# A change to a kernel

A Trainium2 kernel in Tile. Each change is traced through the code before it is run; then its result is given, and at the end why.

## The inputs

From the reference program:

~~~python
D_MODEL = 2048
BATCH = 1
SEQ = 256
DEPTH = 1
GRID_W = 64
D_ATTN = D_MODEL // 2
HEAD_DIM = 128
N_ATTN_HEADS = D_ATTN // HEAD_DIM
WIN_R = 8
WIN_C = 16
D_REC = D_MODEL - D_ATTN
REC_BLOCKS = 8
REC_BLOCK_W = D_REC // REC_BLOCKS
CONV_W = 4
C_RG = 8.0
D_IN_PROJ = 3 * D_ATTN + 2 * D_REC
D_FF = -(-8 * D_MODEL // (3 * 256)) * 256
D_PLE = 256
EPS = 1e-6
NEG_INF = -1e9
kernel_name = "hymba_natten_rglru_sandwich_encoder"
_drawn_inputs = setup_inputs
def setup_inputs(seed: int = 0) -> dict:
    key = jax.random.key(seed)
    ks = jax.random.split(key, 32)
    f32 = jnp.float32
    def nrm(k, shape, scale):
        return jax.random.normal(k, shape, f32) * scale
    def gain(k, n):
        return 1.0 + 0.02 * jax.random.normal(k, (DEPTH, n), f32)
    u = jax.random.uniform(ks[10], (DEPTH, 2, D_REC), f32, minval=0.9, maxval=0.999)
    a0 = u ** (1.0 / C_RG)
    lam = jnp.log(a0) - jnp.log1p(-a0)
    return {
        "x": nrm(ks[0], (BATCH, SEQ, D_MODEL), 1.0),
        "p": nrm(ks[1], (DEPTH, BATCH, SEQ, D_PLE), 1.0),
        "g_mix_pre": gain(ks[2], D_MODEL),
        "w_in": nrm(ks[3], (DEPTH, D_MODEL, D_IN_PROJ), D_MODEL ** -0.5),
        "rpb": nrm(ks[4], (DEPTH, N_ATTN_HEADS, 2 * WIN_R - 1, 2 * WIN_C - 1), 0.02),
        "conv_w": nrm(ks[5], (DEPTH, CONV_W, D_REC), CONV_W ** -0.5),
        "conv_b": nrm(ks[6], (DEPTH, D_REC), 0.01),
        "w_rg_a": nrm(ks[7], (DEPTH, 2, REC_BLOCKS, REC_BLOCK_W, REC_BLOCK_W), REC_BLOCK_W ** -0.5),
        "b_rg_a": nrm(ks[8], (DEPTH, 2, D_REC), 0.01),
        "w_rg_i": nrm(ks[9], (DEPTH, 2, REC_BLOCKS, REC_BLOCK_W, REC_BLOCK_W), REC_BLOCK_W ** -0.5),
        "b_rg_i": nrm(ks[11], (DEPTH, 2, D_REC), 0.01),
        "lam": lam,
        "g_attn_out": gain(ks[12], D_ATTN),
        "g_rec_out": gain(ks[13], D_REC),
        "w_out": nrm(ks[14], (DEPTH, D_ATTN + D_REC, D_MODEL), (D_ATTN + D_REC) ** -0.5),
        "g_mix_post": gain(ks[15], D_MODEL),
        "g_ffn_pre": gain(ks[16], D_MODEL),
        "w_ffn_gate": nrm(ks[17], (DEPTH, D_MODEL, D_FF), D_MODEL ** -0.5),
        "w_ffn_up": nrm(ks[18], (DEPTH, D_MODEL, D_FF), D_MODEL ** -0.5),
        "w_ffn_down": nrm(ks[19], (DEPTH, D_FF, D_MODEL), D_FF ** -0.5),
        "g_ffn_post": gain(ks[20], D_MODEL),
        "g_ple_pre": gain(ks[21], D_MODEL),
        "w_ple_gate": nrm(ks[22], (DEPTH, D_MODEL, D_MODEL), D_MODEL ** -0.5),
        "w_ple_proj": nrm(ks[23], (DEPTH, D_PLE, D_MODEL), D_PLE ** -0.5),
        "g_ple_post": gain(ks[24], D_MODEL),
    }
def setup_inputs(seed=0):
    import zlib
    import numpy as np
    out = dict(_drawn_inputs(seed))
    spreads = {}
    factors = {'rpb': 5.932,
     'b_rg_a': 31.33,
     'b_rg_i': 8.0,
     'g_attn_out': 17.079,
     'g_rec_out': 16.081,
     'g_mix_post': 3.761,
     'g_ffn_pre': 3.951,
     'g_ffn_post': 19.011,
     'g_ple_pre': 32.015,
     'g_ple_post': 25.097}
    for name, (base, spread) in spreads.items():
        noise = np.random.default_rng([zlib.crc32(name.encode()), seed]).standard_normal(out[name].shape)
        drawn = base * np.exp(spread * noise) if base else spread * noise
        out[name] = __import__('jax').numpy.asarray(drawn.astype(out[name].dtype))
    for name, factor in factors.items():
        out[name] = (out[name] * factor).astype(out[name].dtype)
    return out
~~~

## The kernel

This version passes the check below. Parts that the changes do not touch are left out, as marked.

~~~python
from contextlib import ExitStack
import numpy as np
import concourse.bass as bass
import concourse.tile as tile
from concourse import mybir
from concourse._compat import with_exitstack
from concourse.masks import make_identity
F32 = mybir.dt.float32
F32R = mybir.dt.float32r
AF = mybir.ActivationFunctionType
ALU = mybir.AluOpType
AX = mybir.AxisListType
P = 128
S = 256
NT = S // P
D = 2048
KD = D // P
DA = 1024
H = 8
DR = 1024
NB = 8
DFF = 5632
DP = 256
N = 512
# ... lines 25 to 30 left out
SCALE = 128 ** -0.5
# ... lines 32 to 39 left out
    VEC_COLS[_n] = (_at, _w)
    _at += _w
NVEC = _at
# ... lines 43 to 56 stand in the diff
        self.free = {k: [0.0] * n for k, n in slots.items()}
# ... lines 58 to 69 stand in the diff
            except StopIteration:
                self.tasks.remove(task)
# ... lines 72 to 77 stand in the diff
        if isinstance(task.op, Event):
# ... lines 79 to 84 stand in the diff
        s = max(self.clk[eng], task.ready)
        if take:
            if not self.free[take]:
                return None
            s = max(s, min(self.free[take]))
        if tables and self.tables not in tables:
            s += self.TABLE
        return s
    def _best(self, idle):
        best = None
        for task in list(self.tasks):
# ... lines 96 to 107 stand in the diff
            self.free[take].remove(min(self.free[take]))
        if tables and self.tables not in tables:
# ... lines 110 to 123 stand in the diff
        while event.t is None:
            b = self._best(True)
            assert b is not None, [(t.gen.__name__, t.op) for t in self.tasks]
            self._run(*b)
        return event.t
    def main(self, cost, *after):
        t = max([self.clk["pe"]] + [self.reach(e) for e in after])
        self.clk["pe"] = max(t, self.clk["pe"]) + cost
COPY = None
EXP, SIG, SQRT, GELU, SILU = ("e",), ("s",), ("q",), ("g",), ("u",)
TANH = ("e", "s")
def act(n, tables=COPY, take=None, give=None):
    return ("act", 0.15 + 0.00082 * n, tables, take, give)
def dve(n, take=None, give=None):
    return ("dve", 0.08 + 0.00104 * n, None, take, give)
def pe(cost, take=None, give=None):
    return ("pe", cost, None, take, give)
def dma(kb, take=None):
    return ("dma", kb / 340.0, None, take, None)
@with_exitstack
def layer(ctx: ExitStack, tc: tile.TileContext, a: dict, out: bass.AP):
    nc = tc.nc
    const = ctx.enter_context(tc.tile_pool(name="const", bufs=1))
    wp = ctx.enter_context(tc.tile_pool(name="wp", bufs=W_BUFS))
    at = ctx.enter_context(tc.tile_pool(name="at", bufs=1))
    ps = ctx.enter_context(tc.tile_pool(name="ps", bufs=4, space=bass.MemoryType.PSUM))
    plan = Plan(wr=R_BUFS, w=W_BUFS, sm=SM_BUFS, ev=1, mid=2, bt=2)
# ... lines 151 to 153 left out
        return ps.tile([P, 2, S], F32, tag="sm", name=name, bufs=SM_BUFS)
    def raw_tile():
        return wp.tile([P, 2, N], F32, tag="wr", name="wr", bufs=R_BUFS)
# ... lines 157 to 162 left out
    eps = const.tile([P, 1], F32, name="eps")
    nc.gpsimd.memset(eps, EPS)
    def col(name, i):
        c = VEC_COLS[name][0] + i
        return vec[:, c : c + 1]
# ... lines 168 to 170 left out
    def split(hi, lo, src, n, give=None):
        yield act(n)
        nc.scalar.copy(hi, src)
        yield dve(n, give=give)
        nc.vector.tensor_tensor(out=lo, in0=src, in1=f32(hi), op=ALU.subtract)
    def gained_split(hi, lo, src, g, give=None):
        yield act(S)
        nc.scalar.activation(hi, src, AF.Copy, scale=g)
        yield dve(S, give=give)
# ... lines 180 to 183 left out
        yield pe(0.44, take="sm")
        tr = bank("tr")
# ... lines 186 to 191 left out
    def mm3(o, lh, ll, rh, rl, start, stop):
        nc.tensor.matmul(o, lh, rh, start=start, stop=False)
        nc.tensor.matmul(o, lh, rl, start=False, stop=False)
        nc.tensor.matmul(o, ll, rh, start=False, stop=stop)
    def rstd_of(ss, n, dst, tmp):
        yield act(ss.shape[-1], SQRT)
        nc.scalar.activation(tmp, ss, AF.Sqrt, bias=eps, scale=1.0 / n)
        yield dve(ss.shape[-1])
        nc.vector.reciprocal(dst, tmp)
    def done(event):
        event.t = plan.now
    def hT_pair(n):
        return (
            at.tile([P, KD, S], F32R, tag="hT_hi", name=f"{n}_hi"),
            at.tile([P, KD, S], F32R, tag="hT_lo", name=f"{n}_lo"),
        )
    def big(i, n, dt=F32R):
        return at.tile([P, 8, S], dt, tag=f"big{i}", name=n)
    class Act:
        def __init__(self, pairs):
            self.at = {}
            self.ev = [Event() for _ in range(pairs)]
        def blocks(self, hi, lo, base, n, first=0):
            for i in range(n):
                self.at[base + i] = (hi[:, first + i, :], lo[:, first + i, :])
    class Chunk:
        def __init__(self, post, before=None):
            self.post, self.before, self.accs, self.free = post, before, None, Event()
    tiles = []
    segs = []
    def seg(chunk, w, n0, lhs, ks, first=True, last=True, after=None):
        s = (chunk, lhs, ks, first, last, after, len(tiles))
        for k, _ in ks:
            tiles.append((w, k, n0))
        segs.append(s)
    raws, his, los = {}, {}, {}
    ev_raw, ev_hi, ev_lo = {}, {}, {}
    extra_loads = {}
    big_w = {}
    def load_stream():
        for i, (w, k, n0) in enumerate(tiles):
# ... lines 233 to 235 left out
            yield dma(512, take="wr")
            raws[i] = raw_tile()
            nc.sync.dma_start(
# ... lines 239 to 246 stand in the diff
                yield act(2 * N)
                his[i], los[i] = big_w[i][0](), big_w[i][1]()
            else:
                yield act(2 * N, take="w")
                his[i] = wp.tile([P, 2, N], F32R, tag="wh", name="wh")
                los[i] = wp.tile([P, 2, N], F32R, tag="wl", name="wl")
            nc.scalar.copy(his[i], raws[i])
# ... lines 254 to 259 stand in the diff
                out=los[i], in0=raws.pop(i), in1=f32(his[i]), op=ALU.subtract
# ... lines 261 to 269 stand in the diff
                st, sp = start and j == 0, stop and j == 1
# ... lines 271 to 276 stand in the diff
            plan.reach(opened[-2].free)
        opened.append(chunk)
        chunk.accs = [ps.tile([P, N], F32, tag="acc", name=f"acc{t}") for t in range(NT)]
    def run_seg(s):
        chunk, lhs, ks, first, last, after, i0 = s
        if after:
            after()
        if first:
# ... lines 285 to 298 stand in the diff
            plan.add(chunk.post(chunk), plan.clk["pe"] + plan.SEM)
            plan.run()
# ... lines 301 to 314 stand in the diff
                xs[k], a["xT"][2 * k * P : (2 * k + 2) * P, :].rearrange("(k p) s -> p k s", p=P)
# ... lines 316 to 332 stand in the diff
                yield from gained_split(
                    hT_hi[:, b, :], hT_lo[:, b, :], xs[k][:, j, :], col("g_mix_pre", b)
                )
            done(hT.ev[k])
# ... lines 337 to 348 stand in the diff
    ev_c8 = Event()
    def decay():
        lam = cols("lam")
        la = [const.tile([P, 16], F32, name=f"la{i}") for i in range(4)]
# ... lines 353 to 385 left out
        yield dve(16)
        nc.vector.tensor_scalar(out=c8, in0=c8, scalar1=C_RG, scalar2=None, op0=ALU.mult)
        done(ev_c8)
# ... lines 389 to 398 stand in the diff
        nc.gpsimd.memset(xp[:, :, 0:2], 0.0)
        nc.gpsimd.memset(xp[:, :, S + 2 : S + 4], 0.0)
        t1["xp"] = xp
        for n in ("xc",):
            t1[n] = p1.tile([P, 2, S], F32, name=n)
        for n in ("xch", "xcl"):
            t1[n] = p1.tile([P, 2, S], F32R, name=n)
        for n in ("r", "ig", "av", "th"):
            t1[n] = p1.tile([P, 2, 2, S], F32, name=n)
        for n in ("gh", "gl"):
            t1[n] = p1.tile([P, 8, P], F32R, name=n)
        for n in ("qh", "ql", "kh", "kl"):
            t1[n] = p1.tile([P, HB, S], F32R, name=n)
# ... lines 412 to 428 stand in the diff
        for t in range(NT):
            yield act(N, tables, take="ev" if t == 0 else None)
            if e is None:
# ... lines 432 to 435 left out
    ev_rec = [Event() for _ in range(5)]
    def xr_post(hf):
        def post(ch):
            e = yield from evac(ch, AF.Copy, COPY)
            if hf:
                yield ev_rec[hf]
            xp = t1["xp"]
            for b in range(0, HB, 2):
                tr = yield from transposed(e, b)
                if b == 2:
                    plan.free["ev"].append(plan.now)
                yield act(2 * S, give="sm")
                nc.scalar.copy(xp[:, b : b + 2, 2 : S + 2], tr)
            for u in range(2):
                yield from rec_unit(hf * HB + 2 * u, xp[:, 2 * u : 2 * u + 2, :])
            done(ev_rec[hf + 1])
        return post
    def load_gates(b0, raw, here):
        yield dma(512)
        for z in range(2):
            for i, wn in enumerate(("w_rg_a", "w_rg_i")):
                nc.sync.dma_start(
# ... lines 458 to 468 stand in the diff
        for b in range(2):
            for j in range(4):
                w = col("conv_w", j * 8 + b0 + b)
# ... lines 472 to 477 left out
                else:
                    nc.vector.scalar_tensor_tensor(
                        out=xc[:, b, :], in0=xp[:, b, j : j + S], scalar=w, in1=xc[:, b, :],
                        op0=ALU.mult, op1=ALU.add,
# ... lines 482 to 488 stand in the diff
                yield pe(0.66, take="sm")
                pg[z] = bank("pg")
                for c in range(2):
# ... lines 492 to 494 left out
            for z in range(2):
                for c in range(2):
                    yield act(S, SIG, give="sm" if c else None)
# ... lines 498 to 503 stand in the diff
                for c in range(2):
                    w = z * 8 + b0 + c
                    yield act(S, tab)
# ... lines 507 to 543 stand in the diff
        nc.tensor.matmul(pb[:, 0, :], ones, ss, start=True, stop=True)
        rb = const.tile([P, S], F32, name=f"rb_{name}")
        yield act(S, SQRT, give="sm")
        nc.scalar.activation(rb, pb[:, 0, :], AF.Sqrt, bias=eps, scale=1.0 / DA)
# ... lines 548 to 559 stand in the diff
                    plan.free["ev"].append(plan.now)
# ... lines 561 to 611 stand in the diff
    def load_biases():
        for h in range(H):
            yield dma(256, take="bt")
# ... lines 615 to 625 stand in the diff
                sl = slice(t * P, (t + 1) * P)
# ... lines 627 to 633 stand in the diff
            nc.vector.tensor_reduce(
                out=st[:, 0, :], in_=pr, op=ALU.max, axis=AX.X, negate=True
            )
            for t in range(NT):
                yield act(S, EXP)
                nc.scalar.activation(
                    pr[:, t, :], pr[:, t, :], AF.Exp, bias=st[:, 0, t : t + 1],
                    accum_out=st[:, 1, t : t + 1],
# ... lines 642 to 644 left out
            for t in range(NT):
                yield dve(S // 2)
                nc.vector.tensor_scalar(
# ... lines 648 to 658 stand in the diff
            if g:
                yield ev_att[0]
            for t in range(NT):
                r = rstd_x[:, t : t + 1]
                yield act(N)
                nc.scalar.activation(vh[:, t, :], ch.accs[t], AF.Copy, scale=r)
            for t in range(NT):
                r = rstd_x[:, t : t + 1]
                yield dve(N)
                nc.vector.scalar_tensor_tensor(
                    out=vl[:, t, :], in0=ch.accs[t], scalar=r, in1=f32(vh[:, t, :]),
# ... lines 670 to 689 stand in the diff
            nc.vector.tensor_scalar(
                out=attnT[:, h, :], in0=po[:, 0, :], scalar1=col("g_attn_out", h), scalar2=None,
                op0=ALU.mult,
            )
            yield act(S, give="sm")
# ... lines 695 to 714 stand in the diff
                out=attnT[:, sl, :], in0=attnT[:, sl, :],
                in1=ra[:, None, :].to_broadcast([P, 2, S]), op=ALU.mult,
            )
            yield from split(at_hi[:, sl, :], at_lo[:, sl, :], attnT[:, sl, :], 2 * S)
            done(mixT.ev[b // 2])
    O_Q, O_K, O_V, O_X, O_G = 0, DA, 2 * DA, 3 * DA, 3 * DA + DR
    KS = [(k, k) for k in range(0, KD, 2)]
# ... lines 722 to 734 stand in the diff
            plan.reach(e)
        p1_ctx.close()
        rs = ctx.enter_context(tc.tile_pool(name="rs", bufs=1))
        t2["pool"] = rs
        for n in ("h", "mg", "ple"):
            t2[n] = rs.tile([P, NT, D], F32, name=n)
        t2["pTh"] = rs.tile([P, 2, S], F32R, name="pTh")
# ... lines 742 to 746 left out
    ev_gain = {}
    def load_gain(n):
        yield dma(1024)
        g = t2["pool"].tile([P, D], F32, tag="gain", name=f"gain_{n}")
        nc.sync.dma_start(g, a[n].to_broadcast([P, D]))
        t2["gain"] = g
    def load_p2():
# ... lines 754 to 764 stand in the diff
    class Sub:
        def __init__(self, name, gain, gname):
            self.name, self.gname = name, gname
            self.ss = const.tile([P, NT, 4], F32, name=f"ss_{name}")
            self.chunks = [Event() for _ in range(4)]
            ev_gain[name] = Event()
            self.gain = gain
# ... lines 772 to 778 stand in the diff
                    yield dve(N)
                    nc.vector.tensor_tensor(out=mg[:, t, sl], in0=src, in1=mg[:, t, sl], op=ALU.add)
                    src = mg[:, t, sl]
                yield act(N)
                junk = rs.tile([P, N], F32, tag="junk", name="junk", bufs=2)
# ... lines 784 to 794 stand in the diff
    def next_norm(sub, nxt, rstd, ev_rstd, g_next):
        for e in sub.chunks:
            yield e
# ... lines 798 to 800 left out
        tot, rt, ro = small(f"tot_{n}"), small(f"rt_{n}"), small(f"ro_{n}")
        yield dve(64)
        nc.vector.tensor_reduce(out=tot, in_=sub.ss, op=ALU.add, axis=AX.X)
        yield from rstd_of(tot, D, ro, rt)
        yield ev_h
# ... lines 806 to 812 stand in the diff
                nc.vector.scalar_tensor_tensor(
                    out=h[:, t, sl], in0=mg[:, t, sl], scalar=ro[:, t : t + 1], in1=h[:, t, sl],
# ... lines 815 to 821 stand in the diff
                yield act(N)
                junk = t2["pool"].tile([P, N], F32, tag="junk", name="junk", bufs=2)
                nc.scalar.activation(junk, h[:, t, sl], AF.Square, accum_out=ssh[:, t, c : c + 1])
        tot, rt = small(f"toth_{n}"), small(f"rth_{n}")
# ... lines 826 to 833 left out
        sl = slice(c * N, (c + 1) * N)
# ... lines 835 to 852 left out
    mix = Sub("mix", "g_mix_post", "g_ffn_pre")
    hF = Act(KD // 2)
    rstd_f, ev_rf = small("rstd_f"), Event()
    def sub_post(sub, c, add=False, after=None):
        def post(ch):
            yield from sub.chunk(c, ch, add)
            if c == 3:
                plan.add(after(), plan.now)
        return post
    def after_mix():
# ... lines 863 to 875 stand in the diff
    hP = Act(KD // 2)
    rstd_p, ev_rp = small("rstd_p"), Event()
    es = {}
    def gate_post(f):
        def post(ch):
# ... lines 881 to 912 left out
        def __init__(self, name):
            super().__init__(KD // 2)
            self.name, self.halves = name, {}
# ... lines 916 to 939 left out
    for part, (f0, f1) in enumerate(parts):
# ... lines 941 to 945 left out
        for c in range(4):
            last = part == len(parts) - 1
            post = sub_post(ffn, c, True, after_ffn) if last else down_post(part, c)
            seg(Chunk(post), "w_ffn_down", c * N, mid,
                [(f0 * 4 + k, k) for k in range(0, (f1 - f0) * 4, 2)])
# ... lines 951 to 962 stand in the diff
        junk = rs.tile([P, N], F32, tag="junk", name="junk", bufs=2)
        nc.scalar.activation(junk, e, AF.Square, accum_out=ple.ss[:, t, c : c + 1])
        yield dve(N)
        nc.vector.tensor_tensor(out=t2["mg"][:, t, sl], in0=e, in1=t2["gain"][:, sl], op=ALU.mult)
    def gated_post(c):
        def post(ch):
            yield ev_rp
            yield ev_gain["ple"]
            for t in range(NT):
                yield from ple_piece(c, ch, t)
            done(ch.free)
# ... lines 974 to 984 stand in the diff
            yield dve(N)
            nc.vector.scalar_tensor_tensor(
                out=h[:, t, sl], in0=mg[:, t, sl], scalar=ro, in1=h[:, t, sl],
# ... lines 988 to 991 left out
    last = Chunk(None)
    for c in range(3):
        seg(Chunk(gated_post(c)), "w_ple_gate", c * N, hP, KS)
    seg(last, "w_ple_gate", 3 * N, hP, KS)
# ... lines 996 to 1001 stand in the diff
            i = 2 * (n // 2) + part
            if i not in bw:
                bw[i] = big(i, f"bw{i}").rearrange("p (w k m) s -> p w k (m s)", w=2, k=2)
            return bw[i][:, n % 2, :, :]
        return f
    ev_big = Event()
# ... lines 1008 to 1021 stand in the diff
        open_chunk(chunk)
# ... lines 1023 to 1031 stand in the diff
            plan.reach(e)
    assert not plan.tasks, [t.op for t in plan.tasks]
def kernel(**inputs):
# ... lines 1035 to 1072 left out
~~~

## The check

Each version is built for the chip and then run in the instruction-level simulator with its race detector on. The run must end, and the outputs must be finite and agree with the reference within bounds. A version can fail by a data race, a semaphore race, a deadlock, NaN or inf, wrong values, a read of memory that it has not written, or a refusal by the build. The simulator fills memory that was never written with NaN and refuses most reads of bytes that still belong to an earlier tile. Tile gives a tile its slot at its first write; tiles of one tag take their slots in the order in which the code first writes them, while other ready work may be reordered; a deadlock over slots is found when the kernel is built. The race detector takes semaphore waits and drains, with what follows from them, as order. Queue order serves between TensorE's matmuls and transposes, except in the row-tile case below; on another engine it does not order a compute instruction's write after an earlier compute instruction's read, whatever the distance. It also counts as data races, when nothing orders them, two engines on one PSUM bank and 32-partition quadrant, reads included; two matmuls from different row tiles of one tiling mode into one bank and quadrant; and two Pool instructions in which different Q7 cores both read or both write the same 16 partitions, the cores being counted from each operand's start partition. A wait on an engine's compute instruction covers its earlier compute instructions. Most reads of SBUF or PSUM bytes last written under another tensor's name are refused, padding included.

## Change 1, to the kernel above

~~~diff
--- before.py
+++ after.py
@@ -43,14 +43,16 @@
 W_BUFS = 4
 R_BUFS = 4
 SM_BUFS = 4
+LATE = 0.8
 class Event:
     t = None
 class Task:
-    def __init__(self, gen, ready):
-        self.gen, self.ready, self.op = gen, ready, None
+    def __init__(self, gen, ready, late):
+        self.gen, self.ready, self.sure, self.late, self.op = gen, ready, ready, late, None
 class Plan:
     SEM = 0.15
     TABLE = 1.3
+    LATENCY = 2.0
     MARGIN = 0.4
     def __init__(self, **slots):
         self.clk = {"act": 0.0, "dve": 0.0, "pe": 0.0, "dma": 0.0}
@@ -58,12 +60,12 @@
         self.tables = None
         self.tasks = []
         self.now = 0.0
-    def add(self, gen, ready=0.0):
-        t = Task(gen, ready)
+    def add(self, gen, ready=0.0, late=0.0):
+        t = Task(gen, ready, late)
         self.tasks.append(t)
         self._next(t)
-    def _next(self, task):
-        self.now = task.ready
+    def _next(self, task, now=None):
+        self.now = task.ready if now is None else now
         while True:
             try:
                 task.op = next(task.gen)
@@ -72,6 +74,7 @@
                 return
             if isinstance(task.op, Event) and task.op.t is not None:
                 task.ready = self.now = max(task.ready, task.op.t)
+                task.sure = max(task.sure, task.op.t)
                 continue
             return
     def _start(self, task):
@@ -79,6 +82,7 @@
             if task.op.t is None:
                 return None
             task.ready = max(task.ready, task.op.t)
+            task.sure = max(task.sure, task.op.t)
             self._next(task)
             return self._start(task) if task in self.tasks else None
         eng, _, tables, take, _ = task.op
@@ -96,12 +100,16 @@
             s = self._start(task)
             if s is None:
                 continue
-            if task.op[0] == "pe" and not idle and s + self.MARGIN > self.clk["pe"] + 1e-9:
-                if max(task.ready, 0.0) + self.MARGIN > self.clk["pe"]:
+            if not idle:
+                if task.op[0] == "pe":
+                    if task.sure + self.MARGIN > self.clk["pe"] or s > self.clk["pe"]:
+                        continue
+                elif s >= self.clk["pe"]:
                     continue
-            if best is None or s < best[0] - 0.05:
-                best = (s, task)
-        return best
+            late = task.late() if callable(task.late) else task.late
+            if best is None or s + late < best[0] - 0.05:
+                best = (s + late, s, task)
+        return best and best[1:]
     def _run(self, s, task):
         eng, cost, tables, take, give = task.op
         if take:
@@ -110,14 +118,17 @@
             self.tables = tables[0]
         end = s + cost
         self.clk[eng] = end
-        task.ready = end + (2.0 if eng == "dma" else self.SEM)
+        task.ready = s if eng == "dma" else end + self.SEM
+        task.sure = end - self.MARGIN if eng == "pe" else task.ready
+        if eng == "pe" and not give:
+            task.ready = end
         if give:
             self.free[give].append(task.ready)
-        self._next(task)
+        self._next(task, end + self.LATENCY if eng == "dma" else None)
     def run(self):
         while True:
             b = self._best(False)
-            if b is None or b[0] >= self.clk["pe"]:
+            if b is None:
                 return
             self._run(*b)
     def reach(self, event):
@@ -239,8 +250,12 @@
                 raws[i], a[w][k * P : (k + 2) * P, n0 : n0 + N].rearrange("(k p) n -> p k n", p=P)
             )
             done(ev_raw[i])
+    at_hi, at_lo, at_pe = [0], [0], [0]
+    def lateness(at):
+        return LATE if at[0] - at_pe[0] >= 2 else -LATE
     def hi_stream():
         for i in range(len(tiles)):
+            at_hi[0] = i
             yield ev_raw[i]
             if i in big_w:
                 yield big_w[i][2]
@@ -254,6 +269,7 @@
             done(ev_hi[i])
     def lo_stream():
         for i in range(len(tiles)):
+            at_lo[0] = i
             yield ev_hi[i]
             yield dve(2 * N, give="wr")
             nc.vector.tensor_tensor(
@@ -261,9 +277,10 @@
             )
             done(ev_lo[i])
     MM = 0.216
-    def products(i, kx, lhs, accs, ts, start, stop):
-        wh, wl = his[i], los[i]
+    def products(i, kx, lhs, accs, ts, start, stop, *after):
         for j in range(2):
+            plan.main(6 * MM * len(ts) / NT, ev_lo[i], lhs.ev[kx // 2], *after)
+            wh, wl = his[i], los[i]
             hi, lo = lhs.at[kx + j]
             for t in ts:
                 sl = slice(t * P, (t + 1) * P)
@@ -271,6 +288,14 @@
                 nc.tensor.matmul(accs[t], hi[:, sl], wh[:, j, :], start=st, stop=False)
                 nc.tensor.matmul(accs[t], hi[:, sl], wl[:, j, :], start=False, stop=False)
                 nc.tensor.matmul(accs[t], lo[:, sl], wh[:, j, :], start=False, stop=sp)
+            at_pe[0] = max(at_pe[0], i)
+            if j:
+                free_w(i)
+            plan.run()
+    def free_w(i):
+        if i not in keep:
+            plan.free["w"].append(plan.clk["pe"])
+    keep = set()
     opened = []
     def open_chunk(chunk):
         if len(opened) >= 2:
@@ -285,14 +310,10 @@
             open_chunk(chunk)
         for n, (_, kx) in enumerate(ks):
             i = i0 + n
-            before = [ev_lo[i], lhs.ev[kx // 2]]
-            if first and n == 0 and len(opened) > 2:
-                before.append(opened[-3].free)
-            plan.main(12 * MM, *before)
-            products(i, kx, lhs, chunk.accs, range(NT), first and n == 0, last and n == len(ks) - 1)
-            plan.free["w"].append(plan.clk["pe"])
+            before = [opened[-3].free] if first and n == 0 and len(opened) > 2 else []
+            products(i, kx, lhs, chunk.accs, range(NT), first and n == 0,
+                     last and n == len(ks) - 1, *before)
             his.pop(i), los.pop(i)
-            plan.run()
         if last:
             if chunk.before:
                 chunk.before()
@@ -301,14 +322,11 @@
     hT = Act(KD // 2)
     hT_hi, hT_lo = hT_pair("hT0")
     hT.blocks(hT_hi, hT_lo, 0, KD)
-    sp_ctx = ExitStack()
-    sp = sp_ctx.enter_context(tc.tile_pool(name="sp", bufs=1))
-    xs, ev_xs = [], [Event() for _ in range(KD // 2)]
-    xn, ev_xn = [], [Event() for _ in range(NT)]
-    for k in range(KD // 2):
-        xs.append(sp.tile([P, 2, S], F32, name=f"xs{k}"))
-    for t in range(NT):
-        xn.append(sp.tile([P, D], F32, name=f"xn{t}"))
+    xs_half = [big(i, f"xs{i}", F32) for i in range(2)]
+    xs = [xs_half[k // 4][:, 2 * (k % 4) : 2 * (k % 4) + 2, :] for k in range(KD // 2)]
+    ev_xs = [Event() for _ in range(KD // 2)]
+    xn = [big(2 + t, f"xn{t}", F32).rearrange("p k s -> p (k s)") for t in range(NT)]
+    ev_xn = [Event() for _ in range(2 * NT)]
     def load_xs(k):
         def f():
             nc.sync.dma_start(
@@ -316,17 +334,18 @@
             )
             done(ev_xs[k])
         return (256, f)
-    def load_xn(t):
+    def load_xn(i):
         def f():
-            nc.sync.dma_start(xn[t], a["x"][t * P : (t + 1) * P, :])
-            done(ev_xn[t])
-        return (1024, f)
+            t, c = i // 2, slice(i % 2 * DA, (i % 2 + 1) * DA)
+            nc.sync.dma_start(xn[t][:, c], a["x"][t * P : (t + 1) * P, c])
+            done(ev_xn[i])
+        return (512, f)
     for k in range(KD // 2):
         extra_loads.setdefault(k, []).append(load_xs(k))
-    for t in range(NT):
-        extra_loads.setdefault(8 + t, []).append(load_xn(t))
-    def make_hT():
-        for k in range(KD // 2):
+    for i in range(2 * NT):
+        extra_loads.setdefault(8 + i, []).append(load_xn(i))
+    def make_hT(odd):
+        for k in range(odd, KD // 2, 2):
             yield ev_xs[k]
             for j in range(2):
                 b = 2 * k + j
@@ -337,12 +356,17 @@
     rstd_x = const.tile([P, NT], F32, name="rstd_x")
     ev_x = Event()
     def norm_x():
-        ss = const.tile([P, NT], F32, name="ss_x")
-        for t in range(NT):
-            yield ev_xn[t]
-            yield act(D)
-            nc.scalar.activation(xn[t], xn[t], AF.Square, accum_out=ss[:, t : t + 1])
-        yield from rstd_of(ss, D, rstd_x, const.tile([P, NT], F32, name="rt_x"))
+        ss = const.tile([P, NT, 2], F32, name="ss_x")
+        for i in range(2 * NT):
+            t, c = i // 2, i % 2
+            v = xn[t][:, c * DA : (c + 1) * DA]
+            yield ev_xn[i]
+            yield act(DA)
+            nc.scalar.activation(v, v, AF.Square, accum_out=ss[:, t, c : c + 1])
+        tot = const.tile([P, NT], F32, name="tot_x")
+        yield dve(64)
+        nc.vector.tensor_reduce(out=tot, in_=ss, op=ALU.add, axis=AX.X)
+        yield from rstd_of(tot, D, rstd_x, const.tile([P, NT], F32, name="rt_x"))
         done(ev_x)
     c8 = const.tile([P, 16], F32, name="c8")
     nc8 = const.tile([P, 16], F32, name="nc8")
@@ -389,10 +413,7 @@
     t1 = {}
     p1_ctx = ExitStack()
     def open_p1():
-        plan.reach(ev_x)
-        for e in hT.ev:
-            plan.reach(e)
-        sp_ctx.close()
+        t1["hs"], t1["rec_hi"] = big(0, "hs", F32), big(1, "rec_hi")
         p1 = p1_ctx.enter_context(tc.tile_pool(name="p1", bufs=1))
         t1["pool"] = p1
         xp = p1.tile([P, HB, S + 4], F32, name="xp")
@@ -412,17 +433,20 @@
         for n in ("vh", "vl"):
             t1[n] = p1.tile([P, NT, N], F32R, name=n)
         for n in ("ph", "pl"):
-            t1[n] = p1.tile([P, HB, NT, S], F32R, name=n)
-        t1["pr"] = p1.tile([P, NT, S], F32, name="pr")
-        t1["st"] = p1.tile([P, 3, NT], F32, name="st")
+            t1[n] = p1.tile([P, 2, NT, S], F32R, name=n)
+        for n in range(2):
+            t1["pr", n] = p1.tile([P, NT, S], F32, name=f"pr{n}")
+            t1["st", n] = p1.tile([P, 3, NT], F32, name=f"st{n}")
+        for n in ("sqr", "sqa"):
+            t1[n] = p1.tile([P, 2, S], F32, name=n)
     HB = 4
-    hs = big(0, "hs", F32)
-    rec_hi, rec_lo = big(1, "rec_hi"), big(2, "rec_lo")
-    attnT = big(3, "attnT", F32)
+    mixT = Act(KD // 2)
     ssr = const.tile([P, S], F32, name="ssr")
     ssa = const.tile([P, S], F32, name="ssa")
-    mixT = Act(KD // 2)
-    mixT.blocks(rec_hi, rec_lo, 8, NB)
+    def second_tiles():
+        plan.reach(ev_x)
+        t1["rec_lo"], t1["attnT"] = big(2, "rec_lo"), big(3, "attnT", F32)
+        mixT.blocks(t1["rec_hi"], t1["rec_lo"], 8, NB)
     def evac(ch, func, tables):
         yield ev_x
         e = None
@@ -458,11 +482,16 @@
                     raw[:, 4 * z + 2 * i : 4 * z + 2 * i + 2, :],
                     a[wn][z, b0 : b0 + 2].rearrange("n c d -> c n d"),
                 )
+        there = Event()
+        done(there)
+        yield there
+        yield from split(t1["gh"], t1["gl"], raw, 2 * N)
         done(here)
     def rec_unit(b0, xp):
         xc, xch, xcl = t1["xc"], t1["xch"], t1["xcl"]
         r, ig, av, th = t1["r"], t1["ig"], t1["av"], t1["th"]
         gh, gl = t1["gh"], t1["gl"]
+        hs = t1["hs"]
         raw = av.rearrange("p z c (m d) -> p (z c m) d", d=P)
         here = Event()
         plan.add(load_gates(b0, raw, here), plan.now)
@@ -482,7 +511,7 @@
                     )
         yield from split(xch, xcl, xc, 2 * S)
         yield here
-        yield from split(gh, gl, raw, 2 * N)
+        gated = [Event() for _ in range(2)]
         for i, (dst, bn) in enumerate(((r, "b_rg_a"), (ig, "b_rg_i"))):
             pg = [None] * 2
             for z in range(2):
@@ -498,6 +527,8 @@
                     nc.scalar.activation(
                         dst[:, z, c, :], pg[z][:, c, :], AF.Sigmoid, bias=col(bn, z * 8 + b0 + c)
                     )
+                if i:
+                    plan.add(gate_input(z, gated[z]), plan.now)
         yield ev_c8
         for dst, func, tab, sc in ((th, AF.Tanh, TANH, c8), (av, AF.Exp, EXP, nc8)):
             for z in range(2):
@@ -507,37 +538,47 @@
                     nc.scalar.activation(
                         dst[:, z, c, :], r[:, z, c, :], func, scale=sc[:, w : w + 1]
                     )
-        yield dve(4 * S)
-        nc.vector.tensor_tensor(
-            out=ig, in0=ig, in1=xc[:, None, :, :].to_broadcast([P, 2, 2, S]), op=ALU.mult
-        )
-        yield act(4 * S)
-        nc.scalar.activation(r, av, AF.Square)
-        yield dve(4 * S)
-        nc.vector.scalar_tensor_tensor(
-            out=r, in0=r, scalar=1.0, in1=th, op0=ALU.add, op1=ALU.mult
-        )
-        yield act(4 * S, SQRT)
-        nc.scalar.activation(r, r, AF.Sqrt)
-        yield dve(4 * S)
-        nc.vector.tensor_tensor(out=ig, in0=ig, in1=r, op=ALU.mult)
+        both = [Event() for _ in range(2)]
         for z in range(2):
-            for c in range(2):
-                yield dve(S)
-                if z == 0:
-                    nc.vector.tensor_tensor_scan(
-                        hs[:, b0 + c, :], av[:, z, c, :], ig[:, z, c, :], 0.0,
-                        op0=ALU.mult, op1=ALU.add,
-                    )
-                else:
-                    nc.vector.tensor_tensor_scan(
-                        th[:, z, c, ::-1], av[:, z, c, ::-1], ig[:, z, c, ::-1], 0.0,
-                        op0=ALU.mult, op1=ALU.add,
-                    )
+            plan.add(scans(z, b0, gated[z], both), plan.now)
+        for e in both:
+            yield e
         yield dve(2 * S)
         nc.vector.tensor_tensor(
             out=hs[:, b0 : b0 + 2, :], in0=hs[:, b0 : b0 + 2, :], in1=th[:, 1, :, :], op=ALU.add
         )
+    def gate_input(z, gated):
+        yield dve(2 * S)
+        nc.vector.tensor_tensor(
+            out=t1["ig"][:, z, :, :], in0=t1["ig"][:, z, :, :], in1=t1["xc"], op=ALU.mult
+        )
+        done(gated)
+    def scans(z, b0, gated, both):
+        r, ig, av, th = (t1[n][:, z, :, :] for n in ("r", "ig", "av", "th"))
+        hs = t1["hs"]
+        yield act(2 * S)
+        nc.scalar.activation(r, av, AF.Square)
+        yield dve(2 * S)
+        nc.vector.scalar_tensor_tensor(
+            out=r, in0=r, scalar=1.0, in1=th, op0=ALU.add, op1=ALU.mult
+        )
+        yield act(2 * S, SQRT)
+        nc.scalar.activation(r, r, AF.Sqrt)
+        yield gated
+        yield dve(2 * S)
+        nc.vector.tensor_tensor(out=ig, in0=ig, in1=r, op=ALU.mult)
+        for c in range(2):
+            yield dve(S)
+            if z == 0:
+                nc.vector.tensor_tensor_scan(
+                    hs[:, b0 + c, :], av[:, c, :], ig[:, c, :], 0.0, op0=ALU.mult, op1=ALU.add
+                )
+            else:
+                nc.vector.tensor_tensor_scan(
+                    th[:, c, ::-1], av[:, c, ::-1], ig[:, c, ::-1], 0.0,
+                    op0=ALU.mult, op1=ALU.add,
+                )
+        done(both[z])
     def group_rstd(ss, name):
         yield pe(0.44, take="sm")
         pb = bank(f"pb_{name}")
@@ -548,12 +589,22 @@
         yield dve(S)
         nc.vector.reciprocal(rb, rb)
         return rb
+    def add_squares(ss, sq, first):
+        yield dve(S)
+        if first:
+            nc.vector.tensor_tensor(out=ss, in0=sq[:, 0, :], in1=sq[:, 1, :], op=ALU.add)
+            return
+        nc.vector.tensor_tensor(out=ss, in0=ss, in1=sq[:, 0, :], op=ALU.add)
+        yield dve(S)
+        nc.vector.tensor_tensor(out=ss, in0=ss, in1=sq[:, 1, :], op=ALU.add)
     def yg_post(hf):
         def post(ch):
             b0 = hf * HB
             e = yield from evac(ch, AF.Gelu_apprx_tanh, GELU)
             yield ev_rec[hf + 1]
-            yield ev_rec[hf + 2]
+            hs, sq = t1["hs"], t1["sqr"]
+            if hf:
+                yield ev_rec[3]
             for b in range(0, HB, 2):
                 tr = yield from transposed(e, b)
                 if b == 2:
@@ -561,51 +612,47 @@
                 h2 = hs[:, b0 + b : b0 + b + 2, :]
                 yield dve(2 * S, give="sm")
                 nc.vector.tensor_tensor(out=h2, in0=tr, in1=h2, op=ALU.mult)
-            sq = t1["th"].rearrange("p z c s -> p (z c) s")
-            yield act(HB * S)
-            nc.scalar.activation(sq, hs[:, b0 : b0 + HB, :], AF.Square)
-            yield dve(2 * S)
-            nc.vector.tensor_tensor(out=sq[:, 0:2, :], in0=sq[:, 0:2, :], in1=sq[:, 2:4, :], op=ALU.add)
-            if hf:
-                yield dve(S)
-                nc.vector.tensor_tensor(out=ssr, in0=ssr, in1=sq[:, 0, :], op=ALU.add)
-                yield dve(S)
-                nc.vector.tensor_tensor(out=ssr, in0=ssr, in1=sq[:, 1, :], op=ALU.add)
-            else:
-                yield dve(S)
-                nc.vector.tensor_tensor(out=ssr, in0=sq[:, 0, :], in1=sq[:, 1, :], op=ALU.add)
+                yield act(2 * S)
+                nc.scalar.activation(sq, h2, AF.Square)
+                yield from add_squares(ssr, sq, b0 + b == 0)
             done(ev_rec[hf + 3])
             if not hf:
                 return
             rb = yield from group_rstd(ssr, "rec")
-            for b in range(0, NB, 2):
-                for c in range(2):
-                    yield dve(S)
-                    nc.vector.scalar_tensor_tensor(
-                        out=hs[:, b + c, :], in0=hs[:, b + c, :], scalar=col("g_rec_out", b + c),
-                        in1=rb, op0=ALU.mult, op1=ALU.mult,
-                    )
-                sl = slice(b, b + 2)
-                yield from split(rec_hi[:, sl, :], rec_lo[:, sl, :], hs[:, sl, :], 2 * S)
-                done(mixT.ev[4 + b // 2])
+            for odd in range(2):
+                plan.add(rec_norm(odd, rb), plan.now)
         return post
-    ev_k = [Event() for _ in range(2)]
-    ev_heads = [Event() for _ in range(2)]
+    def rec_norm(odd, rb):
+        hs, rec_hi, rec_lo = t1["hs"], t1["rec_hi"], t1["rec_lo"]
+        for b in range(2 * odd, NB, 4):
+            for c in range(2):
+                yield dve(S)
+                nc.vector.scalar_tensor_tensor(
+                    out=hs[:, b + c, :], in0=hs[:, b + c, :], scalar=col("g_rec_out", b + c),
+                    in1=rb, op0=ALU.mult, op1=ALU.mult,
+                )
+            sl = slice(b, b + 2)
+            yield from split(rec_hi[:, sl, :], rec_lo[:, sl, :], hs[:, sl, :], 2 * S)
+            done(mixT.ev[4 + b // 2])
+    ev_in = Event()
+    ev_v = [Event() for _ in range(2)]
     ev_att = [Event() for _ in range(2)]
     def qk_post(g, which):
         def post(ch):
             hi, lo = t1[which + "h"], t1[which + "l"]
             e = yield from evac(ch, AF.Copy, COPY)
             if g:
-                yield ev_heads[0]
+                yield ev_p[HB - 2]
+                yield ev_p[HB - 1]
             for b in range(0, HB, 2):
                 tr = yield from transposed(e, b)
                 if b == 2:
                     plan.free["ev"].append(plan.now)
                 yield from split(hi[:, b : b + 2, :], lo[:, b : b + 2, :], tr, 2 * S, give="sm")
             if which == "k":
-                done(ev_k[g])
-                plan.add(heads(g), plan.now)
+                for lane in range(2):
+                    plan.add(heads(g, lane), plan.now)
+                plan.add(attend(g), plan.now)
         return post
     bts = {}
     ev_bt = [Event() for _ in range(H)]
@@ -615,11 +662,14 @@
             bts[h] = t1["pool"].tile([P, NT, S], F32, tag="bt", name="bt", bufs=2)
             nc.sync.dma_start(bts[h], a["bias"][h].rearrange("(t q) k -> q t k", q=P))
             done(ev_bt[h])
-    def heads(g):
+    ev_p = [Event() for _ in range(H)]
+    ev_pv = [Event() for _ in range(H // 2)]
+    def heads(g, lane):
         qh, ql, kh, kl = (t1[n] for n in ("qh", "ql", "kh", "kl"))
-        pr, st = t1["pr"], t1["st"]
-        for b in range(HB):
-            yield ev_bt[g * HB + b]
+        pr, st = t1["pr", lane], t1["st", lane]
+        for b in range(lane, HB, 2):
+            h = g * HB + b
+            yield ev_bt[h]
             yield pe(0.66, take="sm")
             sc = bank("sc")
             for t in range(NT):
@@ -627,7 +677,7 @@
                 mm3(sc[:, t, :], qh[:, b, sl], ql[:, b, sl], kh[:, b, :], kl[:, b, :], True, True)
             yield dve(2 * S, give="sm")
             nc.vector.scalar_tensor_tensor(
-                out=pr, in0=sc, scalar=SCALE, in1=bts[g * HB + b], op0=ALU.mult, op1=ALU.add
+                out=pr, in0=sc, scalar=SCALE, in1=bts[h], op0=ALU.mult, op1=ALU.add
             )
             plan.free["bt"].append(plan.now)
             yield dve(2 * S)
@@ -648,11 +698,13 @@
                     out=pr[:, t, :], in0=pr[:, t, :], scalar1=st[:, 2, t : t + 1], scalar2=None,
                     op0=ALU.mult,
                 )
-            if g and b == 0:
-                yield ev_att[0]
             tr = yield from transposed(pr, 0)
-            yield from split(t1["ph"][:, b, :, :], t1["pl"][:, b, :, :], tr, 2 * S, give="sm")
-        done(ev_heads[g])
+            if h >= 2:
+                yield ev_pv[h // 2 - 1]
+            yield from split(
+                t1["ph"][:, lane, :, :], t1["pl"][:, lane, :, :], tr, 2 * S, give="sm"
+            )
+            done(ev_p[h])
     def v_post(g):
         def post(ch):
             vh, vl = t1["vh"], t1["vl"]
@@ -670,20 +722,23 @@
                     op0=ALU.mult, op1=ALU.subtract,
                 )
             done(ch.free)
-            yield ev_heads[g]
-            yield from attend(g)
+            done(ev_v[g])
         return post
     def attend(g):
-        ph, pl, vh, vl, sq = (t1[n] for n in ("ph", "pl", "vh", "vl", "pr"))
+        ph, pl, vh, vl, sq, attnT = (t1[n] for n in ("ph", "pl", "vh", "vl", "sqa", "attnT"))
+        yield ev_v[g]
         for b in range(0, HB, 2):
+            h = g * HB + b
+            yield ev_p[h]
+            yield ev_p[h + 1]
             yield pe(1.32, take="sm")
             po = bank("po")
             for c in range(2):
                 sl = slice((b + c) * P, (b + c + 1) * P)
                 for t in range(NT):
-                    mm3(po[:, c, :], vh[:, t, sl], vl[:, t, sl], ph[:, b + c, t, :],
-                        pl[:, b + c, t, :], t == 0, t == NT - 1)
-            h = g * HB + b
+                    mm3(po[:, c, :], vh[:, t, sl], vl[:, t, sl], ph[:, c, t, :],
+                        pl[:, c, t, :], t == 0, t == NT - 1)
+            done(ev_pv[h // 2])
             yield act(2 * S)
             nc.scalar.activation(sq, po, AF.Square)
             yield dve(S)
@@ -695,20 +750,19 @@
             nc.scalar.activation(
                 attnT[:, h + 1, :], po[:, 1, :], AF.Copy, scale=col("g_attn_out", h + 1)
             )
-            yield dve(S)
-            if h:
-                nc.vector.tensor_tensor(out=ssa, in0=ssa, in1=sq[:, 0, :], op=ALU.add)
-                yield dve(S)
-                nc.vector.tensor_tensor(out=ssa, in0=ssa, in1=sq[:, 1, :], op=ALU.add)
-            else:
-                nc.vector.tensor_tensor(out=ssa, in0=sq[:, 0, :], in1=sq[:, 1, :], op=ALU.add)
+            yield from add_squares(ssa, sq, h == 0)
         done(ev_att[g])
         if not g:
             return
         ra = yield from group_rstd(ssa, "attn")
+        yield ev_in
         at_hi, at_lo = hT_pair("attn")
         mixT.blocks(at_hi, at_lo, 0, H)
-        for b in range(0, H, 2):
+        for odd in range(2):
+            plan.add(attn_norm(odd, ra, at_hi, at_lo), plan.now)
+    def attn_norm(odd, ra, at_hi, at_lo):
+        attnT = t1["attnT"]
+        for b in range(2 * odd, H, 4):
             sl = slice(b, b + 2)
             yield dve(2 * S)
             nc.vector.tensor_tensor(
@@ -722,13 +776,12 @@
     def start_biases():
         plan.add(load_biases(), plan.clk["pe"])
     for n, (n0, post) in enumerate((
-        (O_X, xr_post(0)), (O_Q, qk_post(0, "q")), (O_K, qk_post(0, "k")),
-        (O_X + N, xr_post(1)), (O_V, v_post(0)), (O_G, yg_post(0)),
-        (O_Q + N, qk_post(1, "q")), (O_K + N, qk_post(1, "k")),
-        (O_G + N, yg_post(1)), (O_V + N, v_post(1)),
+        (O_X, xr_post(0)), (O_V, v_post(0)), (O_Q, qk_post(0, "q")), (O_K, qk_post(0, "k")),
+        (O_X + N, xr_post(1)), (O_V + N, v_post(1)), (O_Q + N, qk_post(1, "q")),
+        (O_K + N, qk_post(1, "k")), (O_G, yg_post(0)), (O_G + N, yg_post(1)),
     )):
-        seg(Chunk(post, None if n else open_p1), "w_in", n0, hT, KS,
-            after=start_biases if n == 2 else None)
+        seg(Chunk(post, (open_p1, second_tiles)[n] if n < 2 else None), "w_in", n0, hT, KS,
+            after=start_biases if n == 3 else None)
     t2 = {}
     def open_p2():
         for e in mixT.ev:
@@ -754,11 +807,14 @@
         yield from load_gain("g_mix_post")
         done(ev_gain["mix"])
         yield dma(256)
+        here = Event()
         nc.sync.dma_start(t2["pw"], a["pT"].rearrange("(k p) s -> p k s", p=P))
+        done(here)
         for t in range(NT):
             yield dma(1024)
             nc.sync.dma_start(t2["h"][:, t, :], a["x"][t * P : (t + 1) * P, :])
         done(ev_h)
+        yield here
         yield from split(t2["pTh"], t2["pTl"], t2["pw"], 2 * S)
         pT.blocks(t2["pTh"], t2["pTl"], 0, 2)
         done(pT.ev[0])
@@ -772,7 +828,10 @@
         def chunk(self, c, ch, add=False):
             sl = slice(c * N, (c + 1) * N)
             mg, rs = t2["mg"], t2["pool"]
-            yield ev_gain[self.name]
+            early = ev_gain[self.name].t is None
+            if add and early:
+                yield ev_gain[self.name]
+                early = False
             for t in range(NT):
                 src = ch.accs[t]
                 if add:
@@ -784,11 +843,22 @@
                 nc.scalar.activation(
                     junk, src, AF.Square, accum_out=self.ss[:, t, c : c + 1]
                 )
-                yield dve(N)
-                nc.vector.tensor_tensor(
-                    out=mg[:, t, sl], in0=src, in1=t2["gain"][:, sl], op=ALU.mult
-                )
+                if early:
+                    yield act(N)
+                    nc.scalar.copy(mg[:, t, sl], src)
+                else:
+                    yield dve(N)
+                    nc.vector.tensor_tensor(
+                        out=mg[:, t, sl], in0=src, in1=t2["gain"][:, sl], op=ALU.mult
+                    )
             done(ch.free)
+            if early:
+                yield ev_gain[self.name]
+                for t in range(NT):
+                    yield dve(N)
+                    nc.vector.tensor_tensor(
+                        out=mg[:, t, sl], in0=mg[:, t, sl], in1=t2["gain"][:, sl], op=ALU.mult
+                    )
             done(self.chunks[c])
     def small(n, w=NT):
         return const.tile([P, w], F32, name=n)
@@ -806,7 +876,10 @@
         h, mg = t2["h"], t2["mg"]
         hi, lo = hT_pair(f"hT_{n}")
         nxt.blocks(hi, lo, 0, KD)
+        ssh = const.tile([P, NT, 4], F32, name=f"ssh_{n}")
         for c in range(4):
+            if c > 1:
+                yield nxt.ev[2 * c - 4]
             sl = slice(c * N, (c + 1) * N)
             for t in range(NT):
                 yield dve(N)
@@ -815,7 +888,7 @@
                     op0=ALU.mult, op1=ALU.add,
                 )
             plan.add(transpose_h(c, hi, lo, nxt, sub.gname), plan.now)
-        ssh = const.tile([P, NT, 4], F32, name=f"ssh_{n}")
+        yield nxt.ev[6]
         for c in range(4):
             sl = slice(c * N, (c + 1) * N)
             for t in range(NT):
@@ -863,13 +936,15 @@
         return next_norm(mix, hF, rstd_f, ev_rf, ("ffn", "g_ffn_post"))
     R_KS = [(k, k) for k in range(8, KD, 2)]
     A_KS = [(k, k) for k in range(0, 8, 2)]
-    ch = [Chunk(sub_post(mix, c, after=after_mix)) for c in range(4)]
+    ch = [
+        Chunk(sub_post(mix, c, after=after_mix), None if c else open_p2) for c in range(4)
+    ]
     for c in range(2):
-        seg(ch[c], "w_out", c * N, mixT, R_KS, last=False)
+        seg(ch[c], "w_out", c * N, mixT, A_KS, last=False)
     for c in range(2):
-        seg(ch[c], "w_out", c * N, mixT, A_KS, first=False, after=None if c else open_p2)
+        seg(ch[c], "w_out", c * N, mixT, R_KS, first=False)
     for c in range(2, 4):
-        seg(ch[c], "w_out", c * N, mixT, R_KS + A_KS)
+        seg(ch[c], "w_out", c * N, mixT, A_KS + R_KS)
     embedding(0)
     embedding(1)
     ffn = Sub("ffn", "g_ffn_post", "g_ple_pre")
@@ -951,12 +1026,18 @@
     embedding(2)
     embedding(3)
     ple = Sub("ple", "g_ple_post", None)
-    def ple_piece(c, ch, t):
+    def preload(func, tables):
+        yield act(1, tables)
+        nc.scalar.activation(scratch, eps, func)
+    scratch = small("scratch", 1)
+    def ple_piece(c, ch, t, then=None):
         sl = slice(c * N, (c + 1) * N)
         rs = t2["pool"]
         yield act(N, SIG)
         e = rs.tile([P, N], F32, tag="sg", name="sg", bufs=2)
         nc.scalar.activation(e, ch.accs[t], AF.Sigmoid, scale=rstd_p[:, t : t + 1])
+        if then:
+            plan.add(preload(AF.Sqrt, then), plan.now)
         yield dve(N)
         nc.vector.tensor_tensor(out=e, in0=e, in1=t2["ple"][:, t, sl], op=ALU.mult)
         yield act(N)
@@ -974,11 +1055,13 @@
         return post
     ends = [Event() for _ in range(NT)]
     def finish(t, ch):
-        yield from ple_piece(3, ch, t)
+        yield from ple_piece(3, ch, t, SQRT)
         tot, rt, ro = small(f"tote{t}", 1), small(f"rte{t}", 1), small(f"roe{t}", 1)
         yield dve(16)
         nc.vector.tensor_reduce(out=tot, in_=ple.ss[:, t, :], op=ALU.add, axis=AX.X)
         yield from rstd_of(tot, D, ro, rt)
+        if t == 0:
+            yield from preload(AF.Sigmoid, SIG)
         h, mg = t2["h"], t2["mg"]
         for c in range(4):
             sl = slice(c * N, (c + 1) * N)
@@ -996,6 +1079,7 @@
     for i in range(len(tiles)):
         ev_raw[i], ev_hi[i], ev_lo[i] = Event(), Event(), Event()
     i0 = segs[-1][-1]
+    keep.update(range(i0, i0 + 8))
     bw = {}
     def big_part(n, part):
         def f():
@@ -1008,14 +1092,17 @@
     for n in range(4):
         big_w[i0 + n] = (big_part(n, 0), big_part(n, 1), ev_big)
     plan.add(load_stream())
-    plan.add(hi_stream())
-    plan.add(lo_stream())
-    plan.add(make_hT())
+    plan.add(hi_stream(), late=lambda: lateness(at_hi))
+    plan.add(lo_stream(), late=lambda: lateness(at_lo))
+    plan.add(make_hT(0))
+    plan.add(make_hT(1))
     plan.add(norm_x())
     plan.add(decay())
     with tc.manual_schedule():
         for n, s in enumerate(segs[:-1]):
             run_seg(s)
+            if n == 9:
+                ev_in.t = plan.clk["pe"]
             if n == len(segs) - 5:
                 ev_big.t = plan.clk["pe"]
         chunk, lhs, ks, _, _, _, i0 = segs[-1]
@@ -1023,9 +1110,7 @@
         for t in range(NT):
             order = list(range(8)) if t == 0 else [4, 5, 6, 7, 0, 1, 2, 3]
             for n, m in enumerate(order):
-                plan.main(6 * MM, ev_lo[i0 + m], lhs.ev[m], opened[-3].free)
-                products(i0 + m, ks[m][1], lhs, chunk.accs, [t], n == 0, n == 7)
-                plan.run()
+                products(i0 + m, ks[m][1], lhs, chunk.accs, [t], n == 0, n == 7, opened[-3].free)
             plan.add(finish(t, chunk), plan.clk["pe"] + plan.SEM)
             plan.run()
         for e in ends:
~~~

### Trace

1. The diff, hunk by hunk.
 - `Plan`/`Task`: `sure`, `late`, `LATENCY`, `_best` tuple. Host-side ordering only.
 - Weight streams and `products`: `plan.main` and `plan.run` per half tile, `free_w`, `keep`; tags wr, wh, wl.
 - `xs`, `xn` leave pool `sp` for tags big0 to big3; `xn` loads in halves; `make_hT` becomes two tasks; `norm_x` sums a `[P, NT, 2]` tile.
 - `open_p1`, `second_tiles`: `hs`, `rec_hi`, `rec_lo`, `attnT` made later; `ph`/`pl` halved; `pr`, `st` doubled; new `sqr`, `sqa`.
 - `rec_unit` is cut into `load_gates` with split, `gate_input`, `scans`; also `add_squares`, `rec_norm`.
 - `heads` in two lanes, `attend` a task, `attn_norm`; chunk order changed.
 - `open_p2` moves; w_out takes A_KS first; `Sub.chunk` early path; `next_norm` throttled; `preload` of tables.

2. Planner. `_best` keeps `(s + late, s, task)` and returns `best and best[1:]`, so `_run(*b)` still receives `s, task`. In `run`, the old test against `clk["pe"]` moved into `_best`, where a non-PE task with `s >= self.clk["pe"]` is skipped. `_next(task, end + LATENCY)` sets `now` for DMA code, so `done(ev_raw[i])` carries arrival time. `load_gates` continues after DMA with `ready = s`; its `there` event raises it. These are plan times, while real waits come from Tile following emitted order. What matters is whether emitted order is right.

3. Weight tiles. For tile i, j=0: `plan.main(..., ev_lo[i], lhs.ev[kx // 2])`, then `wh, wl = his[i], los[i]`, read after `ev_lo[i]` is reached, so both exist. With j=1, `free_w(i)` comes after the last emitted matmul; `run_seg` pops afterwards. Does the last segment, which uses each tile for t=0 and t=1, free early? `keep.update(range(i0, i0 + 8))` runs before any product, and the slots are never given back. Start is `start and j == 0`, stop `stop and j == 1`, one pair per bank; filler matmuls emitted between halves go to `sm` tiles, other banks. Closed.

4. big0, big1. `xs[k]` is `xs_half[k // 4][:, 2*(k%4) : 2*(k%4)+2, :]`: k=0 rows 0-1, k=3 rows 6-7, k=4 tile 1 rows 0-1, k=7 rows 6-7. `hs` takes big0 at its first scan. Are all `xs` reads emitted before? `open_p1` is chunk 0's `before`, called after chunk 0's products, which reach `lhs.ev[0..7]`; each follows both `gained_split`s. Even k and odd k together cover 0 to 7. Closed.

5. big2, big3. `xn[t]` halves: i=0 is t 0, columns 0:1024; i=3 is t 1, columns 1024:2048. `Square` writes in place and fills `ss[:, t, c : c + 1]` for all four slots before the reduction. `second_tiles` does `plan.reach(ev_x)` at the end of chunk 1; loads sit at stream positions 8 to 11, inside chunk 1. `attend` reads `t1["attnT"]` from chunk 3 onwards, after `second_tiles`. Chunk 0's recurrence reads only `hs`. Closed.

6. `rec_unit`. `raw` is a view of `av`. Order: DMA into `av`, split to `gh`/`gl`, `done(here)`, matmuls after `yield here`, then Exp writes `av`. Does the next unit's DMA overtake the scans reading `av`? The unit waits for `both`, each set after its scan is emitted. `gate_input(z)` is added after both c sigmoids of `ig[:, z]`; `scans` waits on `gated` before `ig *= r`. `r` is overwritten by Square only in `scans`, added after every Tanh and Exp read of `r`. z=1 writes `th[:, 1]` after `(r+1)*th` has read it. The closing add reads `th[:, 1]` and `hs` after both. Values match the old formula.

7. `yg_post`. `sqr` replaces `th`, so the wait on a later recurrence goes; half 0 needs `ev_rec[1]`, half 1 needs `ev_rec[2]` and `ev_rec[3]`, the latter set after half 0's last `add_squares`. `first` holds only for `b0 + b == 0`. Closed.

8. Lanes. Lane 0 handles heads 0, 2; lane 1 heads 1, 3. Before writing slot `lane`, head h≥2 yields `ev_pv[h // 2 - 1]`, set after the `po` matmuls of the preceding pair. `attend` reads `ph[:, c, t, :]` for c = 0, 1, after `ev_p[h]`, `ev_p[h+1]`. Middle trip h=4: waits `ev_pv[1]`. `qk_post(1)` overwrites q/k after `ev_p[2]`, `ev_p[3]`, the last reads of either lane. `v_post(1)` overwrites `vh` after `ev_att[0]`.

9. Does `sqa` collide between `attend(0)` at h=2 and `attend(1)` at h=4? `ev_pv[1]` is set before `Square`, so no event alone orders them. But `ev_v[1]` is set by `v_post(1)` after it yields `ev_att[0]`, and `attend(1)` starts with `yield ev_v[g]`. That closes it.

10. Slots as a cycle? Two lanes can each hold a `tr` while waiting on `ev_pv`; `attend` needs one more of four. `rec_unit` can hold one `pg` while wanting a second; the fourth slot then goes to `po`, `pg` or a transpose, each of which finishes. `ev` has one slot: `qk_post(1, "q")` holds it awaiting `ev_p[3]`, which needs `ev_pv[0]` and `ev_v[0]`, neither needing `ev`. Chunk 7 opens on chunk 5's `free`, needing `ev_att[0]`, all from chunks 0 to 3. The bias pair frees after each lane's read. No cycle is found.

11. hT tags. `attend(1)` makes its pair after `ev_in`, set after segment 9, the last reader of hT0. hF follows all four mix chunks, hence every mixT matmul. A_KS reads `mixT.ev[0..3]`, R_KS `[4..7]`; `attn_norm` sets b//2 = 0, 2 and 1, 3; `rec_norm` sets 4, 6 and 5, 7.

12. `open_p2` is now `ch[0].before`, at the end of its R_KS segment; it reaches every `mixT.ev`, so p1's users are emitted, and it runs before the first mix post needs `t2`. In the early path, PSUM is copied to `mg`, then multiplied by gain after `ev_gain`; adding chunks wait first, so no raw sum is mixed. `done(self.chunks[c])` follows the multiply.

13. `next_norm` yields `nxt.ev[0]` at c=2, `nxt.ev[2]` at c=3, then `nxt.ev[6]`; the transposes of c=0, 1, 3 should set these, though the body of `transpose_h` is left out. Those tasks are already added before each wait. `preload` writes `scratch` from the initialised `eps`; `finish` has many later steps, so the task should be drained before `assert not plan.tasks`.

14. Space: `ph` and `pl` lose 4 KiB each, `pr` gains 2, `sqr` and `sqa` 4; p1 shrinks, `sp` is gone. New operands are fp32 SBUF or PSUM on ACT and DVE, and `sqa` as Square output is SBUF.

15. Weighing: no fault follows from the printed lines. The riskiest new access is `sqa` shared by both attention groups, closed by `ev_v[1]` behind `ev_att[0]`; next is the reuse of big0 to big3, closed by `hT.ev` and `ev_x`. Remaining doubt lies in left-out bodies and slot order. The forecast is a pass.

Verdict before the run: it passes the check (chance of passing: 86 in 100).

### Result

The version passed the check.

## Why change 1 passed

A near version deadlocked:

~~~text
DeadlockException: Deadlock detected!
Tile wr_2366 (needed by I-2367, InstDMACopy from kernel.py::249) is waiting for a slot of tag 'wr' (without tag= or offset=, a tile's tag is its name) of pool 'wp' (bufs=4); all of that tag's slots are held by wr_2234, wr_2254, wr_2270, wr_2309.
Tile attn_hi_2320 (needed by I-2333, InstTensorCopy from kernel.py::184) is waiting for a slot of tag 'hT_hi' of pool 'at' (bufs=1); all of that tag's slots are held by hT0_hi_78.
If the tiles on a line above must be live at the same time, raise bufs= for their tag or give some of them another tag.
  line 1150, in kernel: with tile.TileContext(nc) as tc:
~~~

From that version to this one:

~~~diff
--- before.py
+++ after.py
@@ -635,4 +635,5 @@
             yield from split(rec_hi[:, sl, :], rec_lo[:, sl, :], hs[:, sl, :], 2 * S)
             done(mixT.ev[4 + b // 2])
+    ev_in = Event()
     ev_v = [Event() for _ in range(2)]
     ev_att = [Event() for _ in range(2)]
@@ -755,4 +756,5 @@
             return
         ra = yield from group_rstd(ssa, "attn")
+        yield ev_in
         at_hi, at_lo = hT_pair("attn")
         mixT.blocks(at_hi, at_lo, 0, H)
@@ -1100,4 +1102,6 @@
         for n, s in enumerate(segs[:-1]):
             run_seg(s)
+            if n == 9:
+                ev_in.t = plan.clk["pe"]
             if n == len(segs) - 5:
                 ev_big.t = plan.clk["pe"]
~~~

The easiest place to break is the one slot of tag `hT_hi`/`hT_lo`. `hT_pair("attn")` reuses hT0's slot in pool `at` (bufs=1), while all ten `w_in` chunks read hT0. The rule, from the code and the message: a slot passes on only after the old tile's last reader.

`attend(1)` needs `ev_v[1]` (chunk 5) and the heads started by chunk 7. Without a further wait it can finish while chunks 8 and 9, the two `yg_post` chunks, still have matmuls on hT0 to emit.

The near version lacks `ev_in` and `yield ev_in`. Its message shows `attn_hi_2320` waiting for the slot held by `hT0_hi_78`, and a DMA's `wr_2366` finding all four `wr` slots held.

The likely ring: the copy into `attn_hi`, `nc.scalar.copy(hi, src)` in `split`, sits on ScalarE ahead of later `nc.scalar.copy(his[i], raws[i])`. Those weight tiles are not split, so `wr` is not freed, and the remaining hT0 matmuls never get weights. The message names the two waiting tiles, not this queue order.

In the passing version `if n == 9: ev_in.t = plan.clk["pe"]` comes after `run_seg` of the tenth segment, so every hT0 read is emitted before the first write of the attention pair.

On a chip. No chip run of this version is shown, and a pass in the simulator leaves that open.

The trace in hindsight. The forecast was right. Step 11 decided it: "`ev_in`, set after segment 9, the last reader of hT0" is the line whose absence deadlocked the near version. Step 15 ranks `sqa` and big0 to big3 as riskiest and does not name this one, and step 10's cycle search does not cover the `hT_hi` tag; step 11 closes it all the same.

Recounted: `ev_pv[1]` for h=4, chunk 7 on chunk 5's `free`, 4 KiB lost by each of `ph` and `pl`, and event indices 0, 2, 1, 3 and 4, 6, 5, 7 all hold.

Step 13 rests on the left-out body of `transpose_h`; step 10's claim that each holder finishes is part judgement. The pass settles both for the build and simulator.

To carry over. When a change lets a task run ahead of the main matmul stream and that task first writes a tile of a bufs=1 tag, check that every reader of the old tile is emitted before that write, and that no weight copy those readers need is queued behind it on the same engine.
